# A change to a kernel

A Trainium2 kernel in raw Bass. Each change is traced through the code before it is run; then its result is given, and at the end why.

## The inputs

From the reference program:

~~~python
D_MODEL = 1024
BATCH = 1
SEQ = 256
DEPTH = 2
N_MEM = 256
D_MIX = D_MODEL
CONV_HEADS = 4
CONV_DIM = D_MIX // 4
CONV_WIDTH = 3
REC_HEADS = 4
REC_DIM = D_MIX // 2
REC_HEAD_DIM = REC_DIM // REC_HEADS
REC_EXPAND = 128
REC_FDIM = REC_HEADS * REC_EXPAND
CHUNK = 64
POOL_DIM = D_MIX - CONV_DIM - REC_DIM
POOL_WINDOWS = (2, 4, 8, 16)
POOL_GROUP = POOL_DIM // len(POOL_WINDOWS)
D_IN = 3 * CONV_DIM + 2 * REC_FDIM + 2 * REC_DIM + POOL_DIM
CA_HEADS = 4
CA_HEAD_DIM = D_MODEL // CA_HEADS
D_FF = 2816
ALPHA = (2.0 * DEPTH) ** 0.25
BETA = (8.0 * DEPTH) ** -0.25
LN_EPS = 1e-5
RMS_EPS = 1e-6
DEPTH_2 = 1
PLE_DIM = 256
LRU_WIDTH = D_MODEL
LRU_BLOCKS = 8
LRU_BLOCK = LRU_WIDTH // LRU_BLOCKS
CONV_WIDTH_2 = 4
LRU_C = 8.0
LRU_A_MIN = 0.9
LRU_A_MAX = 0.999
GLA_HEADS = 4
GLA_DK = D_MODEL // 2 // GLA_HEADS
GLA_DV = D_MODEL // GLA_HEADS
GLA_RANK = 16
GLA_TAU = 16.0
GLA_CHUNK = 64
N_EXPERTS = 32
TOP_K = 4
D_FF_2 = D_MODEL
SWIGLU_LIMIT = 7.0
SWIGLU_ALPHA = 1.702
def setup_inputs(seed=0):
    out = dict(first_inputs(seed))
    for name, value in second_inputs(seed + 1).items():
        if name != "x":
            out[name + "_2"] = value
    return out
def setup_inputs(seed=0):
    import zlib
    import numpy as np
    out = dict(_drawn_inputs(seed))
    spreads = {}
    factors = {'rec_norm_g': 4.74,
     'pool_scale': 3.691,
     'ln2_g_2': 8.66,
     'ln2_b_2': 8.146,
     'w_ple_gate_2': 23.656,
     'b_ple_gate_2': 200.0,
     'p_2': 5.97,
     'w_ple_2': 5.932}
    for name, (base, spread) in spreads.items():
        noise = np.random.default_rng([zlib.crc32(name.encode()), seed]).standard_normal(out[name].shape)
        drawn = base * np.exp(spread * noise) if base else spread * noise
        out[name] = __import__('jax').numpy.asarray(drawn.astype(out[name].dtype))
    for name, factor in factors.items():
        out[name] = (out[name] * factor).astype(out[name].dtype)
    return out
~~~

## The kernel

This version passes the check below. Parts that the changes do not touch are left out, as marked.

~~~python
from contextlib import ExitStack, contextmanager
import numpy as np
import concourse.bass as bass
from concourse import mybir
F32 = mybir.dt.float32
F32R = mybir.dt.float32r
U8 = mybir.dt.uint8
ALU = mybir.AluOpType
ACT = mybir.ActivationFunctionType
AX = mybir.AxisListType
P = 128
T = 256
TT = T // P
D = 1024
DT = D // P
# ... lines 16 to 19 left out
RING = 12
SLOT = 2048
# ... lines 22 to 26 left out
EXPERTS = 32
TOPK = 4
LIMIT = 7.0
CAP = 64
# ... lines 31 to 41 left out
WORK = 20804
HDH, HDL, MEMH = Q, PR, MEMT
WH, XH, XL, ML = 6, 9, 10, 11
LNP = {0: KT, 1: PR, 2: KT, 3: IG, "A": IG, "B": IG}
BDOWN, BUPROWS, ROUTER, BEFORE = 5120, TH + 1024, 20000, 20256
EXTRA = (XC, R, 1024, Y, V, IG)
SPARE = RING + len(EXTRA)
CELLS = (6, 7, 8, 9, 10, 11, 0, 1, 12, 13, 2, 3, 4, 5, 14, 15, 16, 17)
TURN = len(CELLS) // 6
TURNS = (EXPERTS - 2) // TURN
HEAD, LAST = 0, TURN + 1
PTOK, PTURN, PLE = AA, AA + 512, TH
# ... lines 54 to 59 stand in the diff
        self.old_place, self.old_per = None, None
        self.slots = {}
        self.iters = {}
    def turn(self):
        self.old_place, self.old_per = self.place, self.per
        self.place, self.per = {}, {}
class Line:
    def __init__(self, book, sem, key, unit=1):
        self.book, self.sem, self.key, self.unit = book, sem, key, unit
        self.n, self.loops = 0, []
    def add(self, name):
        self.n += 1
        assert (self.key, name) not in self.book.place, (self.key, name)
        self.book.place[self.key, name] = (self.n, tuple(self.loops))
        return self.sem
    def at(self, name, plus=0, **iters):
        if self.book.old_place is None:
            return 1
        n, loops = self.book.old_place[self.key, name]
        v = plus + n
        for loop in loops:
            per = self.book.old_per[self.key, loop]
            it = iters[loop] if loop in iters else self.book.iters[loop]
            if per and not (isinstance(it, int) and it == 0):
                v = v + it * per
        return v * self.unit
# ... lines 86 to 100 left out
class Fork:
# ... lines 102 to 105 left out
    def end(self, branch, offset):
        for i, ln in enumerate(self.lines):
            self.book.place[ln.key, (self.name, branch)] = (ln.n, ())
            if self.book.old_place is not None:
                ends = [self.book.old_place[ln.key, (self.name, b)][0] for b in ("few", "many")]
# ... lines 111 to 119 left out
    def level(self, branch, ln):
        mark = (self.name, "level")
        self.book.place[ln.key, mark + (branch,)] = (ln.n, ())
# ... lines 123 to 150 left out
def program(nc, book, a):
    book.iters = {}
    with ExitStack() as ctx:
# ... lines 154 to 157 left out
        with nc.sbuf_tensor("ring", [P, RING, SLOT], F32) as ring, nc.sbuf_tensor("work", [P, WORK], F32) as work:
# ... lines 159 to 162 left out
        work_halves, at = {}, 0
# ... lines 164 to 172 left out
        ident = sb("ident", [P, P])
        ones = sb("ones", [P, P])
# ... lines 175 to 192 left out
        ps = ctx.enter_context(nc.psum_tensor("ps", [P, 8, 512], F32))
        loaded = [line(f"loaded{s}", 16) for s in range(SPARE + 2)]
        used = [line(f"used{s}") for s in range(SPARE + 2)]
        emptied = [line(f"emptied{b}") for b in range(8)]
        pe_full = line("pe_full")
        act_done = line("act_done")
# ... lines 199 to 212 left out
        slot_of = book.slots
# ... lines 214 to 217 left out
        def w(off, size, shape=None, **kw):
            v = work[:, off:off + size]
            return v.rearrange(shape, **kw) if shape else v
# ... lines 221 to 231 left out
        x_both = x_halves[:].rearrange("p (k s t) -> p s k t", s=2, k=DT)
        xh, xl = x_both[:, 0, :, :], x_both[:, 1, :, :]
        mh = work_halves[MEMH][:].rearrange("p (k t) -> p k t", k=DT)
        ml = ring_halves[ML][:].rearrange("p (k t) -> p k t", k=DT)
# ... lines 236 to 241 left out
        def second_half(tile, name):
            if name in half_split:
                return tile.rearrange("p (k n) -> p k n", k=DT)[:, :, P:CH]
# ... lines 245 to 267 left out
                return [((("f1" if tag[0] == 0 else "f2"), tag[1]), "down", c) for c in (8, 9, 10)]
            if tag[0] in (1, 2):
                return [({1: "wo", 2: "co"}[tag[0]] + str(j), tag[1]) for j in (1, 2, 3)]
            return ["w2o1", "w2o2", "w2o3"]
        def before_ln(tag):
# ... lines 273 to 278 stand in the diff
            return ring[:, s, :] if s < RING else w(EXTRA[s - RING], SLOT)
        def weight(i, what, k):
            return ("moe", i, what, k)
        def split_gate(t, j):
            return j in ((1, 3), (1, 3, 0))[t]
        def gate_halves(tile, t):
            tok = slice(t * P, t * P + P)
            if t:
                return tile[:, :, tok]
            return tile.rearrange("p (a c k) t -> p a c k t", a=2, c=2)[:, :, 1, :, tok]
        def gate_high_free(eng, j):
            for what, n in (("u", DT), ("d", 4)):
                for k in range(n):
                    if slot_of.get(weight(LAST, what, k)) == GATE_HIGH[j]:
                        slot_used(eng, weight(LAST, what, k))
        gut = hT[:].rearrange("p k t -> p (k t)")
        rows_of = gut[:, 1024:1536]
        def slot_used(eng, name, plus=0, **iters):
            s = slot_of[name]
            eng.wait_ge(used[s].sem, used[s].at(name, plus + 1, **iters))
# ... lines 299 to 302 left out
        def _(sp):
            xin = a["x"].rearrange("a (t p) n -> p (a t) n", p=P)
            sp.dma_start(ident[:], a["c_ident"]).then_inc(x_in[0].add("ident"), 16)
            for t in range(TT):
                sp.dma_start(h[:, t, :], xin[:, t, :]).then_inc(x_in[t].add("x"), 16)
            pos, size = [0], [WH]
            def load(name, src, shape, part=P, **kw):
                s = pos[0] % size[0]
                pos[0] += 1
                used[s].add(name)
                loaded[s].add(name)
                slot_of[name] = s
                n = 1
                for x in src.shape[1:]:
                    n *= x
                dst = ring[0:part, s, 0:n]
                if shape:
                    dst = dst.rearrange(shape, **kw)
                sp.wait_ge(used[s].sem, used[s].at(name))
                sp.dma_start(dst, src).then_inc(loaded[s].sem, 16)
            def load_pair(name, second, src):
                n = pos[0] % len(CELLS)
                pos[0] += 2
                s, s2 = CELLS[n], CELLS[n + 1]
                loaded[s].add(name)
                for x, i in ((name, s), (second, s2)):
                    used[i].add(x)
                    slot_of[x] = i
                    sp.wait_ge(used[i].sem, used[i].at(x))
                    plain(sp)
                if s < RING:
                    sp.dma_start(ring[:, s:s + 2, :].rearrange("p s n -> p (s n)"), src).then_inc(loaded[s].sem, 16)
                    return
                if s == RING:
                    sp.wait_ge(dve_done.sem, dve_done.at(("y", "g", 3)))
                elif s == RING + 2:
                    slot_used(sp, "w2o3")
                else:
                    sp.wait_ge(h_ready.sem, h_ready.at(("h", ("A",))))
                    sp.wait_ge(dve_done.sem, dve_done.at("rows"))
                    sp.wait_ge(pe_full.sem, pe_full.at(("ple", 1, 1)))
                lo, step = EXTRA[s - RING], EXTRA[s2 - RING] - EXTRA[s - RING]
# ... lines 345 to 350 stand in the diff
                    used[i].add(x)
                    slot_of[x] = i
                sp.dma_start(spare[:], src.rearrange("p (s n) -> p s n", s=2)).then_inc(loaded[SPARE].sem, 16)
            def columns(wt, c0):
                return wt.rearrange("(k p) n -> p k n", p=P)[:, :, c0:c0 + CH]
            def rows(wt, k0, n=2):
                return wt.rearrange("(k p) n -> p k n", p=P)[:, k0:k0 + n, :]
            def ln_params(tag, g, b, i=0):
                at = LNP[tag[0]]
                sp.wait_ge(h_ready.sem, h_ready.at(("h", before_ln(tag))))
                for half, x in enumerate((g, b)):
                    sp.dma_start(w(at + half * D, D), x[i:i + 1, :].to_broadcast([P, D]))\
                        .then_inc(lnp_in.add((tag, half)), 16)
            def params():
                sp.dma_start(cnt[:], a["c_cnt"]).then_inc(prm.add("cnt"), 16)
                sp.dma_start(brout[:], a["b_router_2"]).then_inc(prm.add("brout"), 16)
                def row(name, b, at):
                    src = a[name]
                    flat = {1: "a -> a", 2: "a n -> (a n)", 3: "a b n -> (a b n)"}[len(src.shape)]
                    v = src.rearrange(flat).rearrange("(r n) -> r n", n=P)
                    sp.dma_start(work[at:at + v.shape[0], Y + b * P:Y + b * P + P], v)\
                        .then_inc(prm.add(("row", name)), 16)
                for b, group in enumerate((COLS1, COLS2)):
                    at = 0
                    for nm, n in group:
                        row(nm, b, at)
                        at += n
                for nm, at in COLS_EVEN_ODD.items():
                    sp.dma_start(work[at:at + 4, Y + 384:Y + 640], a[nm].rearrange("a (k n) -> (a k) n", n=CH))\
                        .then_inc(prm.add(("row", nm)), 16)
                row("ln2_g_2", 2, 0)
                row("ln2_b_2", 2, 8)
                sp.wait_ge(dve_done.sem, dve_done.at("zeros"))
                pool_w = a["pool_w"].rearrange("l g c d -> c (l g) d")
                for L in range(LAYERS):
                    for g in range(4):
                        lo = 64 * (g % 2)
                        sp.dma_start(wpool[lo:lo + 64, L, g // 2, lo:lo + 64], pool_w[:, L * 4 + g, :])\
                            .then_inc(prm.add("all" if (L, g) == (LAYERS - 1, 3) else ("wpool", L, g)), 16)
            lng, lnb = (a[x].rearrange("l j n -> (l j) n") for x in ("ln_g", "ln_b"))
            def ffn(tag, wg, wu, wd):
# ... lines 392 to 395 left out
                def gate(c):
                    load((tag, "gate", c), g[:, L, :, c * CH:c * CH + CH], "p (k n) -> p k n", k=DT)
                def up(c):
                    load((tag, "up", c), u[:, L, :, c * CH:c * CH + CH], "p (k n) -> p k n", k=DT)
# ... lines 400 to 458 left out
            load("glr", win2.rearrange("(k p) n -> p k n", p=P)[:, :, 5120:5136], "p (k n) -> p k n", k=DT)
# ... lines 460 to 468 left out
            load("glg", a["gla_w_gate_2"].rearrange("a r n -> (a r) n"), None, part=16)
# ... lines 470 to 492 left out
            wup = a["w_up_2"].rearrange("a e (k p r) n -> p (a e) k (r n)", p=P, r=2)
            wdn = a["w_down_2"].rearrange("a e (j p r) n -> p (a e) j (r n)", p=P, r=4)
# ... lines 495 to 499 left out
            load_spare(weight(HEAD, "d", 2), weight(HEAD, "d", 3), wdn[:, 0, 1, :])
            def bias_loads(dst, name):
                src = a["b_down_2"].rearrange("a e n -> (a e) n")
                for g in range(4):
                    sp.dma_start(dst[32 * g:32 * g + 32], src[:, 512 * (g % 2):512 * (g % 2) + 512])\
                        .then_inc(bias_in.add((name, g) if g < 3 else name), 16)
            def expert_up(i, e):
                for k in range(0, DT, 2):
                    load_pair(weight(i, "u", k), weight(i, "u", k + 1), wup[:, e, k // 2, :])
            def expert_down(i, e, js=(0, 2)):
                for j in js:
                    load_pair(weight(i, "d", j), weight(i, "d", j + 1), wdn[:, e, j // 2, :])
            def expert(i, e):
                expert_up(i, e)
                expert_down(i, e)
            pos[0] = 0
            slot_used(sp, "ma3")
            expert_up(HEAD, 0)
            expert_down(HEAD, 0, (0,))
            bias_loads(work[:, BDOWN:BDOWN + 512], "bdown")
            with counted(book, sp, "e", TURNS, loaded + used) as e:
                for i in range(1, LAST):
# ... lines 522 to 528 stand in the diff
            for j in (1, 3, 0, 2):
                load(f"pg{j}", rows(wpg, 2 * j), "p (k n) -> p k n", k=2)
            s = pos[0] % RING
            used[s].add("last norm")
            slot_of["last norm"] = s
            sp.wait_ge(used[s].sem, used[s].at("last norm"))
            for i, x in enumerate(("ln2_g_2", "ln2_b_2")):
                sp.dma_start(ring[:, s, i * D:i * D + D], a[x][0:1, :].to_broadcast([P, D]))\
                    .then_inc(loaded[s].add("last norm" if i else "last norm scale"), 16)
            out = a["out"].rearrange("a (t p) n -> p (a t) n", p=P)
            for t, lo, n in PARTS:
                sp.wait_ge(dve_done.sem, dve_done.at(("out", t, lo, "few")))
                sp.dma_start(out[:, t, lo:lo + n], h[:, t, lo:lo + n]).then_inc(out_done.add((t, lo)), 16)
            sp.wait_ge(out_done.sem, 16 * len(PARTS))
        @block.tensor
        def _(pe):
            for s in range(SPARE + 2):
                pe.sem_inc(used[s].sem, 1)
# ... lines 547 to 553 left out
            def arrived(name, plus=0):
                s = slot_of[name]
                pe.wait_ge(loaded[s].sem, loaded[s].at(name, plus))
                return s
            def release(mm, name):
                mm.then_inc(used[slot_of[name]].sem, 1)
            def full(mm, name):
                mm.then_inc(pe_full.add(name), 1)
            def column_strip(name, bank, pt, xhigh=xh, xlow=xl):
                high, low = high_of(name), ring_halves[slot_of[name]]
                for k in range(DT):
                    o = k * CH + pt * P
                    for n, (wt, x) in enumerate(((high, xhigh), (high, xlow), (low, xhigh))):
                        mm = pe.matmul(ps[:, bank, pt * T:pt * T + T], wt[:, o:o + P], x[:, k, :],
                                       start=(k == 0 and n == 0), stop=(k == DT - 1 and n == 2))
                return mm
            def by_columns(name, bank, xhigh=xh, xlow=xl):
                open_bank(bank, name)
                pe.wait_ge(lo_done.sem, lo_done.at(name))
                for pt in range(2):
                    mm = column_strip(name, bank, pt, xhigh, xlow)
                release(mm, name)
            def by_columns_wide(name, banks):
# ... lines 577 to 579 left out
                high, low = high_of(name), ring_halves[slot_of[name]]
                for pt, b in enumerate(banks):
                    for k in range(DT):
                        o = k * CH + pt * P
                        parts = [(high, ps[:, b, :], x_both[:, :, k, :]), (low, ps[:, b, 0:T], xh[:, k, :])]
                        for n, (wt, out, x) in enumerate(parts if k < DT - 1 else parts[::-1]):
                            mm = pe.matmul(out, wt[:, o:o + P], x, start=(k == 0 and n == 0),
                                           stop=(k == DT - 1 and n == 1))
                release(mm, name)
            def rows_part(name, lhs, kk, t, start=False, stop=False, halves_of=(0, 1)):
                high, low = high_of(name), ring_halves[slot_of[name]]
# ... lines 591 to 629 left out
            def tail(tag, parts):
                def last_part(name, lhs, t):
# ... lines 632 to 780 left out
            def mix(L):
# ... lines 782 to 796 left out
                for j in range(2):
# ... lines 798 to 800 left out
                    for t in range(TT):
                        if j == 0:
                            open_bank(4 + t, ("ri", L))
                        for k in range(4):
                            tok = slice(t * P, t * P + P)
# ... lines 806 to 1053 left out
            for o, terms in ((64, [(ones[:], chosen[0]), (ones[:], chosen[1])]), (0, [(before, chosen[0])]),
                             (32, [(ones[:], chosen[0]), (before, chosen[1])])):
                for i, (lhs, rhs) in enumerate(terms):
                    mm = pe.matmul(ps[:, 0, o:o + 32], lhs, rhs, start=(i == 0), stop=(i == len(terms) - 1))
            full(mm, "pos")
# ... lines 1059 to 1061 left out
            full(pe.transpose(ps[:, 1, 0:P], w(GATES4, P), ident[:]), "gT")
# ... lines 1063 to 1076 left out
            def whole_rows(name, lhs, is_first, is_last, here=False):
                s = slot_of[name] if here else arrived(name)
                for kk in range(2):
                    for t in range(TT):
                        for half in range(2):
                            mm = pe.matmul(ps[:, 4 + 2 * t + half, :], lhs(kk, t),
                                           cell(s)[:, kk * D + half * 512:kk * D + half * 512 + 512],
                                           start=(is_first and kk == 0), stop=(is_last and kk == 1))
                mm.then_inc(used[s].sem, 1)
# ... lines 1086 to 1092 left out
            def combine(name):
                for t in range(TT):
                    for half in range(2):
                        lo = half * CAP
                        mm = pe.matmul(ps[:, 4 + 2 * t + half, :], work[lo:lo + CAP, GGT + t * P:GGT + t * P + P],
                                       work[lo:lo + CAP, YS:YS + 512], start=False, stop=False,
                                       skip_group_check=True)
                        if name == "end few":
                            full(mm, (name, t, half))
                if name != "end few":
                    full(mm, name)
            def few():
                def last_biases():
                    evacuated(1, "gT")
                    pe.wait_ge(bias_in.sem, bias_in.at("last"))
                    for t in range(TT):
                        for half in range(2):
                            pe.matmul(ps[:, 4 + 2 * t + half, :], group(work, t, half)[:, GT:GT + P],
                                      group(spare, t, half)[:, 0, 0:512], start=False, stop=False,
                                      skip_group_check=True)
                def gate_up(ph):
                    for x in range(2):
                        open_bank(x, (ph, "gu", x))
                    def gate_up_half(k, x):
                        s = slot_of[weight(ph, "u", k)]
                        for lo, c0 in ((0, 0), (CAP, D)):
                            mm = pe.matmul(ps[lo:lo + CAP, x, :], work[:, XG + k * CAP:XG + k * CAP + CAP],
# ... lines 1120 to 1138 stand in the diff
                            elif k == DT - 1:
                                full(mm, (ph, "gu", 0))
                def combine_last():
                    pe.wait_ge(emptied[3].sem, emptied[3].at((TURN, "y"), 1, few=TURNS - 1))
                    pe.wait_ge(emptied[2].sem, emptied[2].at((TURN, "GT"), 1, few=TURNS - 1))
                    combine((LAST, "back"))
                def rows_turned(name, turned_name):
                    evacuated(2, name)
                    open_bank(0, turned_name)
                    for b in range(4):
                        mm = pe.transpose(ps[:, 0, b * P:b * P + P],
                                          rows_of[:, bass.ds(CH * (b // 2) + b % 2, P, step=2)], ident[:])
                    full(mm, turned_name)
                def turned(ph, x):
                    pe.wait_ge(emptied[x].sem, emptied[x].at((ph, "gu", x), 1))
                    emptied[x].add((ph, "gut", x))
                    for f in range(4):
                        mm = pe.transpose(ps[:, x, f * P:f * P + P],
                                          gut[:, bass.ds(512 * x + f, P, step=4)], ident[:])
                    full(mm, (ph, "gut", x))
                def gates_turned(ph):
                    open_bank(2, (ph, "GT"))
                    if ph == LAST:
                        pe.wait_ge(dve_done.sem, dve_done.at("last gates"))
                    for t in range(TT):
                        mm = pe.transpose(ps[:, 2, t * P:t * P + P], work[:, GG + t * P:GG + t * P + P], ident[:])
                    full(mm, (ph, "GT"))
                def down(ph):
                    open_bank(3, (ph, "y"))
                    for j in range(4):
# ... lines 1169 to 1175 stand in the diff
                                mm = pe.matmul(ps[half * CAP:half * CAP + CAP, 3, :],
                                               work[:, ACTS + f * CAP:ACTS + f * CAP + CAP],
                                               cell(s)[:, kk * D + half * 512:kk * D + half * 512 + 512],
                                               start=(f == 0), stop=(f == DT - 1))
# ... lines 1180 to 1187 stand in the diff
                    turned(ph, 1)
                    if ph == HEAD:
                        for b in range(4, 8):
# ... lines 1191 to 1201 stand in the diff
                pe.wait_ge(dve_done.sem, dve_done.at("rows in"))
                with counted(book, pe, "few", TURNS, emptied + [pe_full], "e"):
                    for i in range(1, LAST):
                        expert(i)
                expert(LAST)
# ... lines 1207 to 1214 stand in the diff
                        open_bank(bank, (ph, "all", what, j))
                        for pt in range(2):
# ... lines 1217 to 1223 stand in the diff
                                if (j, what, pt) == (3, "u", 1):
                                    mm.then_inc(used[s].sem, 1)
                        if (j, what) != (3, "u"):
                            full(mm, (ph, "all", what, j))
                def down(ph, j):
# ... lines 1229 to 1235 stand in the diff
                    open_acc((ph, "moe"))
                    down(ph, 0)
                    gate_up(ph, 2)
                    down(ph, 1)
                    gate_up(ph, 3)
                    down(ph, 2)
                    down(ph, 3)
                expert_biases()
                expert(HEAD)
                with counted(book, pe, "many", TURNS, emptied + [pe_full], "e"):
                    for i in range(1, LAST):
                        expert(i)
                expert(LAST)
                for t in range(TT):
                    for half in range(2):
                        b = 4 + 2 * t + half
                        open_bank(b, "summed")
# ... lines 1253 to 1266 stand in the diff
                s = slot_of[f"pg{j}"]
                for kk in range(2):
                    k, tok, strip_ = 2 * j + kk, slice(t * P, t * P + P), slice(kk * D + lo, kk * D + lo + n)
                    if split_gate(t, j):
                        high, low = ring_halves[GATE_HIGH[j]], ring_halves[s]
                        terms = [(xh, high), (xl, high), (xh, low)]
# ... lines 1273 to 1280 stand in the diff
                def last_turn(t):
                    b = t_bank(last, t)
                    for x in range(2):
                        open_bank(b + x, ("T", last, t))
                        if branch == "many":
                            pe.wait_ge(dve_done.sem, dve_done.at(("hn" if x else "hn half", last, t)))
                        for k in range(4):
                            mm = pe.transpose(ps[:, b + x, k * P:k * P + P], hn[:, t, strip(last, 4 * x + k)], ident[:])
                        full(mm, ("T half", last, t, x))
                def turned_part(t, j):
                    if j in (0, 2):
                        line = dve_done if j else act_done
                        pe.wait_ge(line.sem, line.at(("turned", last, t, j)))
                    else:
                        b = t_bank(last, t) + j // 2
                        evacuated(b, ("T", last, t))
                def low_made(j):
                    pe.wait_ge(dve_done.sem, dve_done.at(("pg low", j, branch)))
# ... lines 1299 to 1304 stand in the diff
                    for half in range(2):
                        mm = gate_part(half, j, False)
# ... lines 1307 to 1313 stand in the diff
                    for half in range(2):
                        mm = gate_part(half, j, j == 3)
                full(mm, ("pg", 0, branch))
                split_turned(1)
                for b in (2, 3, 4):
# ... lines 1319 to 1322 left out
                    full(mm, ("pg", b, branch))
# ... lines 1324 to 1331 left out
            with pe.If(n < CAP + 1):
                few()
                gate_projection("few")
# ... lines 1335 to 1340 left out
        def _(act):
            def done(ins, name):
                ins.then_inc(act_done.add(name), 1)
            def mine(name):
                act.wait_ge(act_done.sem, act_done.at(name))
            def copy_out(bank, dst, src=None):
                nc.scalar.copy(dst, ps[:, bank, :] if src is None else src).then_inc(emptied[bank].sem, 1)
# ... lines 1348 to 1351 left out
            def high(name):
                s = slot_of[name]
                act.wait_ge(loaded[s].sem, loaded[s].at(name))
                nc.scalar.copy(second_half(high_of(name)[:], name), second_half(ring[:, s, :], name))\
# ... lines 1356 to 1361 left out
            def evac_T(tag, t, gname=None, i=None):
                pe_group(("T", tag, t))
                b = t_bank(tag, t)
                tok = slice(t * P, t * P + P)
                if gname is None:
                    copy_out(b, hT[:, 0:4, tok], ps[:, b, :].rearrange("p (k t) -> p k t", k=4))
                    return
                for k in range(4):
                    ins = nc.scalar.activation(hT[:, k, tok], ps[:, b, k * P:k * P + P], ACT.Identity,
                                               bias=col(gname[1], i + k), scale=col(gname[0], i + k))
                ins.then_inc(emptied[b].sem, 1)
            def x_high(tag, t):
# ... lines 1374 to 1376 left out
                tok = slice(t * P, t * P + P)
# ... lines 1378 to 1472 left out
            def mix(L):
# ... lines 1474 to 1510 left out
                nc.scalar.activation(work[:, Y + 512:Y + 1024], ps[:, 0, :], ACT.Sigmoid).then_inc(emptied[0].sem, 1)
# ... lines 1512 to 1514 left out
                nc.scalar.activation(work[:, Y + 1024:Y + 1536], ps[:, 1, :], ACT.Sigmoid).then_inc(emptied[1].sem, 1)
# ... lines 1516 to 1539 left out
            def cross_attention(L):
# ... lines 1541 to 1552 left out
                def turned(hd, bank):
                    pe_group(("pT", hd, L))
                    copy_out(bank, w(FK + 512 * (hd % 2), 512))
# ... lines 1556 to 1673 left out
            for j in range(4):
# ... lines 1675 to 1679 left out
                nc.scalar.activation(work[:, TH + 512 * (j % 2):TH + 512 * (j % 2) + 512], ps[:, j % 2, :],
                                     ACT.Sigmoid).then_inc(emptied[j % 2].sem, 1)
# ... lines 1682 to 1719 left out
            def few():
# ... lines 1721 to 1724 left out
                def expert(ph):
                    pe_group((ph, "gu", 0))
                    copy_out(0, gut[:, 0:512])
                    slot_used(act, weight(ph, "u", DT - 1))
                    copy_out(1, gut[:, 512:1024])
                    if ph != LAST:
                        pe_group((ph, "xg"))
                        copy_out(2, rows_of)
                    for x in range(2):
                        act.wait_ge(dve_done.sem, dve_done.at((ph, "gh", x)))
                        done(nc.scalar.activation(w(SG + 256 * x, 256), w(GH + 256 * x, 256), ACT.Sigmoid,
                                                  scale=SIG_ALPHA), (ph, "sig", x))
                    if ph != LAST:
                        columns_back((ph, "xgt"))
                    pe_group((ph, "GT"))
                    nc.scalar.copy(w(GGT, 256), ps[:, 2, 0:256]).then_inc(emptied[2].sem, 1)
                    slot_used(act, weight(ph, "d", 3))
                    copy_out(3, w(YS, 512))
# ... lines 1743 to 1746 left out
                expert(HEAD)
                with counted(book, act, "few", TURNS, [act_done], "e"):
                    for i in range(1, LAST):
                        expert(i)
                expert(LAST)
            def many():
                def expert(ph):
                    for j in range(4):
                        act.wait_ge(emptied[2 * (j % 2)].sem, emptied[2 * (j % 2)].at((ph, "all", "g", j), 1))
                        done(nc.scalar.activation(w(SG, 512), w(GH, 512), ACT.Sigmoid, scale=SIG_ALPHA), (ph, "sg", j))
                pe_group("xg0")
                act.sem_inc(emptied[2].sem, 1)
                expert(HEAD)
                with counted(book, act, "many", TURNS, [act_done], "e"):
                    for i in range(1, LAST):
                        expert(i)
                expert(LAST)
            def gated(branch):
                last = ("B", branch)
                def evac_last(t):
                    pe_group(("T half", last, t, 0))
                    b = t_bank(last, t)
                    tok = slice(t * P, t * P + P)
                    for k in range(4):
                        ins = nc.scalar.activation(hT[:, k, tok], ps[:, b, k * P:k * P + P], ACT.Identity,
                                                   bias=col("ln2_b_2", k), scale=col("ln2_g_2", k))
                        if k == 1:
                            done(ins, ("turned", last, t, 0))
                    ins.then_inc(emptied[b].sem, 1)
                def pg_high(j):
                    s = slot_of[f"pg{j}"]
                    gate_high_free(act, j)
                    act.wait_ge(loaded[s].sem, loaded[s].at(f"pg{j}"))
                    done(nc.scalar.copy(ring_halves[GATE_HIGH[j]][:], ring[:, s, :]), ("pg high", j, branch))
# ... lines 1781 to 1784 left out
                def turned_high(t):
                    for b in range(2):
                        bank_empty(t_bank(last, t) + b, ("T", last, t))
                    done(nc.scalar.copy(gate_halves(xh, t), gate_halves(hT, t)), ("gate high", t, branch))
# ... lines 1789 to 1792 left out
                turned_high(0)
                pg_high(3)
                pg_high(0)
                rows_std(1)
                evac_last(1)
                turned_high(1)
# ... lines 1799 to 1805 stand in the diff
            n = act.value_load(most[0:1, 0:1])
            with act.If(n < CAP + 1):
                few()
                gated("few")
                fork.close()
# ... lines 1811 to 1814 left out
            act.wait_ge(out_done.sem, 16 * len(PARTS))
        @block.vector
        def _(dve):
            v = nc.vector
            links = [0]
            def done(ins, name):
                ins.then_inc(dve_done.add(name), 1)
# ... lines 1822 to 1834 left out
            def low(name):
                s = slot_of[name]
                dve.wait_ge(hi_done.sem, hi_done.at(name))
                v.tensor_tensor(second_half(ring_halves[s][:], name), second_half(ring[:, s, :], name),
# ... lines 1839 to 1844 left out
            def evac_T(tag, t, gname=None, i=None):
                pe_group(("T", tag, t))
                b = t_bank(tag, t) + 1
                tok = slice(t * P, t * P + P)
                if gname is None:
                    v.tensor_copy(hT[:, 4:8, tok], ps[:, b, :].rearrange("p (k t) -> p k t", k=4))\
                        .then_inc(emptied[b].sem, 1)
                    return
                for k in range(4):
                    ins = v.tensor_scalar(hT[:, 4 + k, tok], ps[:, b, k * P:k * P + P], col(gname[0], i + 4 + k),
                                          col(gname[1], i + 4 + k), ALU.mult, ALU.add)
                ins.then_inc(emptied[b].sem, 1)
            def x_low(tag, t):
                tok = slice(t * P, t * P + P)
                act_event(("xhigh", tag, t))
                done(v.tensor_tensor(xl[:, :, tok], hT[:, :, tok], xh[:, :, tok].bitcast(F32), ALU.subtract),
# ... lines 1861 to 1902 left out
            def ffn(tag):
                opening = tag == ("f1", 0)
                def high_side(what, c):
                    act_event(("low side", what, tag, c))
                    at, b = (FQ, 2) if what == "gate" else (FK, 0)
                    for pt in range(2):
                        x = w(at + 512 * (c % 2) + pt * T, T)
                        v.tensor_tensor(x, x, ps[:, b + pt, 0:T], ALU.add).then_inc(emptied[b + pt].sem, 1)
# ... lines 1911 to 1940 left out
                for c in range(1, 11):
# ... lines 1942 to 1948 left out
                    if opening and c == 4:
                        s = slot_of["mask"]
                        dve.wait_ge(loaded[s].sem, loaded[s].at("mask"))
                        v.tensor_copy(mask[:].rearrange("p l t -> p (l t)"), ring[:, s, 0:1024])\
                            .then_inc(used[s].sem, 1)
# ... lines 1954 to 2302 left out
            def select(i, name):
                for t in range(TT):
                    pos, chosen, _ = of_expert(i, t)
# ... lines 2306 to 2308 left out
            def few():
                def expert(ph, e):
                    dve.wait_ge(pe_full.sem, pe_full.at((ph, "gut", 0), -1))
                    for t in range(TT):
                        pos, _, gate = of_expert(e, t)
                        ins = v.tensor_scalar(w(GG + t * P, P), w(IOTA, P), pos, gate, ALU.is_equal, ALU.mult)
                    if ph == LAST:
                        done(ins, "last gates")
                    else:
                        select(e + 1, (ph, "sel"))
                    for x in range(2):
                        pe_group((ph, "gut", x))
                        bg, bu = (at_expert(e * 16, BUP + o + 4 * x, 4).rearrange("p (f o) -> p f o", o=1)
                                  .broadcast_to([P, 4, CAP]) for o in (0, 8))
                        gh, uh = (w(o + 256 * x, 256) for o in (GH, UH))
                        tiles = lambda ap: ap.rearrange("p (f c) -> p f c", f=4)
                        gu = ps[:, x, :].rearrange("p (f c) -> p f c", f=4)
                        link(v.tensor_tensor(tiles(gh), gu[:, :, 0:CAP], bg, ALU.add))
                        done(v.tensor_scalar(gh, gh, LIMIT, None, ALU.min), (ph, "gh", x))
                        v.tensor_tensor(tiles(uh), gu[:, :, CAP:P], bu, ALU.add).then_inc(emptied[x].sem, 1)
                        bank_empty(x, (ph, "gut", x))
                        link(v.tensor_scalar(uh, uh, LIMIT, -LIMIT, ALU.min, ALU.max))
                        link(v.scalar_tensor_tensor(out=uh, in0=uh, scalar=1.0, in1=gh, op0=ALU.add, op1=ALU.mult))
                        dve.wait_ge(act_done.sem, act_done.at((ph, "sig", x)))
                        done(v.tensor_tensor(w(ACTS + 256 * x, 256), uh, w(SG + 256 * x, 256), ALU.mult),
                             (ph, "acts", x))
# ... lines 2335 to 2346 left out
            def many():
# ... lines 2348 to 2375 left out
                def expert(ph, e):
                    for j in range(4):
                        swish(ph, e, j)
                    slot_used(dve, weight(ph, "d", 3))
                    for t in range(TT):
                        for half in range(2):
                            b = 4 + 2 * t + half
                            x = hn[:, t, half * 512:half * 512 + 512]
                            v.scalar_tensor_tensor(out=x, in0=ps[:, b, :], scalar=at_expert(e, GATES + 32 * t),
                                                   in1=x, op0=ALU.mult, op1=ALU.add).then_inc(emptied[b].sem, 1)
                    for b in range(4, 8):
                        bank_empty(b, (ph, "moe"))
# ... lines 2388 to 2392 left out
            def finish(branch):
# ... lines 2394 to 2442 left out
                def evac_last(t):
                    pe_group(("T half", last, t, 1))
                    b = t_bank(last, t) + 1
                    tok = slice(t * P, t * P + P)
# ... lines 2447 to 2476 left out
                dve.wait_ge(loaded[s].sem, loaded[s].at("last norm"))
# ... lines 2478 to 2502 left out
        def _(pool):
            g = nc.gpsimd
            def done(ins, name):
                ins.then_inc(pool_done.add(name), 1)
# ... lines 2507 to 2567 left out
ACTT, SGB = 3584, 11776
# ... lines 2569 to 2594 left out
    for _ in range(3):
# ... lines 2596 to 2603 left out
~~~

## The check

Each version is built for the chip and then run in the instruction-level simulator with its race detector on. The run must end, and the outputs must be finite and agree with the reference within bounds. A version can fail by a data race, a semaphore race, a deadlock, NaN or inf, wrong values, a read of memory that it has not written, or a refusal by the build. The simulator fills memory that was never written with NaN and refuses most reads of bytes that still belong to an earlier tile.

## Change 1, to the kernel above

~~~diff
--- before.py
+++ after.py
@@ -54,6 +54,7 @@
 FIRST_PAIR = WH
 GATE_FIRST, GATE_HIGH = 11, {1: 5, 3: 6, 0: 7}
 PARTS = ((0, 0, 512), (0, 512, 512), (1, 0, 512), (1, 512, 256), (1, 768, 256))
+PART_AT = ((0, 0), (1, 0), (2, 0), (3, 0), (3, 256))
 class Book:
     def __init__(self):
         self.place, self.per = {}, {}
@@ -273,6 +274,9 @@
             n, L = tag if len(tag) == 2 else (tag[0], 0)
             return {0: ("x",) if L == 0 else (3, L - 1), 1: (0, L), 2: (1, L), 3: (2, L), "A": (3, LAYERS - 1),
                     "B": ("A",)}[n]
+        def gate_sums(part):
+            b, at = PART_AT[part]
+            return ps[:, b, at:at + PARTS[part][2]]
         def cell(s):
             if s >= SPARE:
                 return spare[:, s - SPARE, :]
@@ -345,6 +349,14 @@
                 off = max(0, lo + 2 * step - WORK)
                 dst = w(lo - off, 2 * step, "p (s n) -> p s n", s=2)[:, :, off:off + SLOT]
                 sp.dma_start(dst, src.rearrange("p (s n) -> p s n", s=2)).then_inc(loaded[s].sem, 16)
+            def load_single(name, src):
+                s = CELLS[pos[0] % len(CELLS)]
+                pos[0] += 1
+                loaded[s].add(name)
+                used[s].add(name)
+                slot_of[name] = s
+                sp.wait_ge(used[s].sem, used[s].at(name))
+                sp.dma_start(cell(s), src).then_inc(loaded[s].sem, 16)
             def load_spare(name, second, src):
                 loaded[SPARE].add(name)
                 for x, i in ((name, SPARE), (second, SPARE + 1)):
@@ -522,7 +534,13 @@
                     expert(i, e * TURN + i)
             slot_used(sp, weight(HEAD, "d", 2))
             bias_loads(spare[:, 0, 0:512], "last")
-            expert(LAST, EXPERTS - 1)
+            for k in (0, 2, 4):
+                load_pair(weight(LAST, "u", k), weight(LAST, "u", k + 1), wup[:, EXPERTS - 1, k // 2, :])
+            for k in (6, 7):
+                load_single(weight(LAST, "u", k), wup[:, EXPERTS - 1, 3, SLOT * (k - 6):SLOT * (k - 5)])
+            expert_down(LAST, EXPERTS - 1, (0,))
+            for j in (2, 3):
+                load_single(weight(LAST, "d", j), wdn[:, EXPERTS - 1, 1, SLOT * (j - 2):SLOT * (j - 1)])
             pos[0], size[0] = GATE_FIRST, RING
             load("bpg", a["b_ple_gate_2"], None, part=1)
             wpg = a["w_ple_gate_2"].rearrange("a k n -> (a k) n")
@@ -1120,19 +1138,17 @@
                                            cell(s)[:, c0 + 512 * x:c0 + 512 * x + 512],
                                            start=(k == 0), stop=(k == DT - 1))
                         return mm
-                    for k in range(DT - 2):
-                        if (ph, k) == (LAST, 4):
+                    for k in range(DT - 2 if ph != LAST else DT - 1):
+                        if (ph, k) == (LAST, 2):
                             combine_last()
                         if k % 2 == 0:
                             arrived(weight(ph, "u", k))
                         for x in range(2):
                             mm = gate_up_half(k, x)
                         release(mm, weight(ph, "u", k))
-                    arrived(weight(ph, "u", DT - 2))
+                    arrived(weight(ph, "u", DT - 2 if ph != LAST else DT - 1))
                     for x in range(2):
-                        for k in (DT - 2, DT - 1):
-                            if (ph, x, k) == (LAST, 1, DT - 1):
-                                turned(LAST, 0)
+                        for k in (DT - 2, DT - 1) if ph != LAST else (DT - 1,):
                             mm = gate_up_half(k, x)
                             if x:
                                 release(mm, weight(ph, "u", k))
@@ -1169,7 +1185,7 @@
                         if j % 2 == 0:
                             pe.wait_ge(dve_done.sem, dve_done.at((ph, "acts", j // 2)))
                         name = weight(ph, "d", j)
-                        s = arrived(name) if j % 2 == 0 else slot_of[name]
+                        s = arrived(name) if j % 2 == 0 or (ph, j) == (LAST, 3) else slot_of[name]
                         for kk in range(2):
                             f = 2 * j + kk
                             for half in range(2):
@@ -1180,8 +1196,7 @@
                         mm.then_inc(used[s].sem, 1)
                 def expert(ph):
                     gate_up(ph)
-                    if ph != LAST:
-                        turned(ph, 0)
+                    turned(ph, 0)
                     if ph != LAST:
                         pe.wait_ge(sel_ready.sem, sel_ready.at((ph, "sel")))
                         gather_rows((ph, "xg"))
@@ -1191,11 +1206,11 @@
                             emptied[b].add("rows in")
                     elif ph != LAST:
                         combine((ph, "back"))
-                    else:
-                        last_biases()
                     if ph != LAST:
                         rows_turned((ph, "xg"), (ph, "xgt"))
                     gates_turned(ph)
+                    if ph == LAST:
+                        last_biases()
                     down(ph)
                 rows_turned("xg0", "xgt0")
                 expert(HEAD)
@@ -1207,8 +1222,10 @@
                 gate_bias("few", 0)
                 evacuated(3, (LAST, "y"))
                 combine("end few")
-                for b in (1, 2, 3):
-                    gate_bias("few", b)
+                gate_bias("few", 1)
+                gate_bias("few", 2)
+                for k in range(5):
+                    pe.matmul(ps[:, 3, 0:P], ident[:], ident[:], start=True, stop=True)
             def many():
                 def gate_up(ph, j):
                     for what, bank, c0 in (("g", 2 * (j % 2), 0), ("u", 2 * (j % 2) + 1, D)):
@@ -1217,7 +1234,7 @@
                             o = c0 + 512 * (j // 2) + 2 * (j % 2) + pt
                             for k in range(DT):
                                 s = slot_of[weight(ph, "u", k)]
-                                if (j, what, pt, k % 2) == (0, "g", 0, 0):
+                                if (j, what, pt) == (0, "g", 0) and (k % 2 == 0 or (ph, k) == (LAST, 7)):
                                     arrived(weight(ph, "u", k))
                                 mm = pe.matmul(ps[:, bank, pt * T:pt * T + T], cell(s)[:, bass.ds(o, P, step=4)],
                                                hT[:, k, :], start=(k == 0), stop=(k == DT - 1))
@@ -1229,7 +1246,7 @@
                     pe.wait_ge(dve_done.sem, dve_done.at((ph, "act", j)))
                     whole_rows(weight(ph, "d", j),
                                lambda kk, t: work[:, ACTT + (2 * j + kk) * T + t * P:ACTT + (2 * j + kk) * T + t * P + P],
-                               j == 0, j == 3, here=j % 2 == 1)
+                               j == 0, j == 3, here=j % 2 == 1 and (ph, j) != (LAST, 3))
                 def expert(ph):
                     gate_up(ph, 0)
                     gate_up(ph, 1)
@@ -1253,14 +1270,14 @@
                         mm = pe.matmul(ps[:, b, :], ident[:], hn[:, t, half * 512:half * 512 + 512],
                                        start=True, stop=True)
                         full(mm, ("end many", t, half))
-                for b in range(4):
+                for b in range(3):
                     gate_bias("many", b)
             def gate_bias(branch, b):
                 row = arrived("bpg")
                 open_bank(b, ("pg", branch))
-                t, lo, n = PARTS[b]
-                mm = pe.matmul(ps[:, b, 0:n], ones[0:1, :], ring[0:1, row, lo:lo + n], start=True, stop=False)
-                if b == 4:
+                _, lo, _ = PARTS[b]
+                mm = pe.matmul(ps[:, b, :], ones[0:1, :], ring[0:1, row, lo:lo + 512], start=True, stop=(b == 3))
+                if b == 3:
                     mm.then_inc(used[row].sem, 1)
             def gate_part(b, j, last_part):
                 t, lo, n = PARTS[b]
@@ -1273,8 +1290,9 @@
                     else:
                         terms = [(hT, ring[:, s, :])]
                     for i, (x, wt) in enumerate(terms):
-                        mm = pe.matmul(ps[:, b, 0:n], x[:, k, tok], wt[:, strip_], start=False,
-                                       stop=(last_part and kk == 1 and i == len(terms) - 1))
+                        mm = pe.matmul(gate_sums(b), x[:, k, tok], wt[:, strip_], start=False,
+                                       stop=(b > 2 or last_part and kk == 1 and i == len(terms) - 1),
+                                       skip_group_check=(b > 2))
                 return mm
             def gate_projection(branch):
                 last = ("B", branch)
@@ -1299,6 +1317,7 @@
                 def split_turned(t):
                     pe.wait_ge(dve_done.sem, dve_done.at(("gate low", t, branch)))
                 last_turn(0)
+                gate_bias(branch, 3)
                 for j in (0, 2):
                     turned_part(0, j)
                     arrived(f"pg{j}")
@@ -1307,7 +1326,6 @@
                     if j == 0:
                         full(mm, ("pg plain", branch))
                 last_turn(1)
-                gate_bias(branch, 4)
                 split_turned(0)
                 for j in (1, 3):
                     low_made(j)
@@ -1799,7 +1817,7 @@
                 nc.scalar.activation(small[:, 62:63], epsc[:, 0:1], ACT.Sigmoid)
                 for b, (t, lo, n) in enumerate(PARTS):
                     pe_group(("pg", b if t else 0, branch))
-                    done(nc.scalar.activation(w(SGB + t * D + lo, n), ps[:, b, 0:n], ACT.Sigmoid),
+                    done(nc.scalar.activation(w(SGB + t * D + lo, n), gate_sums(b), ACT.Sigmoid),
                          ("gate", t, lo, branch))
             act.wait_ge(dve_done.sem, dve_done.at("most"))
             fork = Fork(book, act, "experts", [act_done])
~~~

### Trace

1. The hunks in order.
- `PART_AT` and `gate_sums`: gate parts 3 and 4 move to bank 3, columns 0:256 and 256:512. Part 4 leaves bank 4.
- `load_single`: one cell per DMA, with its own `loaded[s]` and `used[s]` entries.
- SP: the last expert loads u0..u5 as pairs, u6 and u7 singly, d0/d1 as a pair, d2 and d3 singly.
- `few.gate_up`: for LAST the loop runs k = 0..6, `combine_last()` moves from k = 4 to k = 2, the tail handles only k = 7, and the inner `turned(LAST, 0)` goes.
- `few.down`: `arrived` is added for (LAST, 3).
- `few.expert`: `turned(ph, 0)` runs for every phase; `last_biases()` moves after `gates_turned`.
- End of `few`: biases for banks 1 and 2 only, then five matmuls into `ps[:, 3, 0:P]`.
- `many`: `arrived` for u7 and d3 of LAST; biases for banks 0..2.
- `gate_bias`: 512 columns, `stop` and the `used[row]` release at b == 3.
- `gate_part` and the ACT sigmoid use `gate_sums`.
- `gate_projection`: `gate_bias(branch, 3)` follows `last_turn(0)`; `gate_bias(branch, 4)` goes.

2. Cells of the last expert. `TURN` = 3, `TURNS` = 10, `LAST` = 4. HEAD takes positions 0..9. The loop body as built adds 3 × 12 = 36, which gives 46, and 46 mod 18 = 10. So u0..u5 sit in cells 2, 3, 4, 5, 14, 15, u6 in 16, u7 in 17, d0/d1 in 6, 7, d2 in 8, d3 in 9. Those are the cells the pairs had. The position advances by 6 + 2 + 2 + 2 = 12, so d0/d1 still start on an even position. `src` for k = 7 is columns 2048:4096 of `wup[:, 31, 3, :]`, the second half of the pair row, and `cell(17)` is `w(IG, SLOT)`.

3. Does `load_single` lose the extra waits that `load_pair` makes for cells at or above `RING`? Those waits (`("h", ("A",))`, `"rows"`, `("ple", 1, 1)`) have fixed values, and SP executes them in the loop for the same cells 16/17 and again for the pair 14/15 just before. SP has passed them before it issues u6. The reader of the previous weight is covered by `sp.wait_ge(used[s].sem, used[s].at(name))`. The address differs in form: the pair path builds `dst` from `lo`, `step` and `off`, landing at `EXTRA[s]` and `EXTRA[s2]`, the offsets PE reads through `cell(s)`.

4. Semaphore counts. `loaded[17]` and `loaded[9]` each gain one entry for LAST. Does a later count shift wrongly? `loaded[9]` has earlier single loads at most, and `at` returns place × 16, which the one new DMA supplies. `used[s]` gets one `add` per name as before, and each weight is released once: u0..u6 in the loop, u7 in the tail under `if x`. In `few`, k = 6 is even and waits by `arrived`; u7 waits at `arrived(weight(ph, "u", DT - 1))`; d2 by j % 2 == 0, d3 by the new clause. `many` waits at k = 7 and passes `here=False` for d3. All four new DMAs have a waiting reader in both branches.

5. `gate_up(LAST)` order. After k = 6: x = 0, k = 7 stops bank 0 and signals `(ph, "gu", 0)` through `elif k == DT - 1`; x = 1, k = 7 releases u7. Then `turned(4, 0)` waits for `emptied[0]`, which ACT gives after `pe_group((ph, "gu", 0))`. The order of `pe_full` names is unchanged: back, gu 0, gut 0, gut 1, GT. DVE's `at((ph, "gut", 0), -1)` is still the gu 0 signal. `combine_last` at k = 2 keeps its two waits on `emptied[3]` and `emptied[2]`, which depend only on the previous expert, so no cycle arises from the earlier place.

6. `last_biases` after `gates_turned`. It keeps `evacuated(1, "gT")` and the `bias_in` wait, accumulates into banks 4..7 with `start=False`, and `combine("end few")` still follows it on PE. The Trainium skill, PSUM — Partial Sum Buffer, states that matmuls start and complete in program order, so the end-few signals cover it.

7. The five matmuls into `ps[:, 3, 0:P]`. Who last reads bank 3? ACT's `copy_out(3, w(YS, 512))` for LAST, and PE has passed `evacuated(3, (LAST, "y"))` before `combine("end few")`. The fp32 `ident` operands and a 128-column output are legal. They carry no increment, so `emptied[3]` counts are untouched. Their result is overwritten by the later bias matmul, which has `start=True` over all 512 columns.

8. Bank 3 as a shared sum. `PARTS[3]` has lo = 512, so the bias covers ring columns 512:1024: part 3 gets 512:768 at columns 0:256, part 4 gets 768:1024 at 256:512, matching `PART_AT`. The same page states that a start matmul sets the written bits of its columns, and all later matmuls have `start=False`, so both parts add onto the bias. The values come out right. `used[row]` still gets one increment, and bias 3 is now the last reader of the row. Moving it behind `last_turn(0)` raises the question whether `t_bank(last, 0)` includes bank 3; `t_bank` is left out. `open_bank(3, ...)` waits on `emptied[3]` in any case.

9. PE writes against ACT reads in bank 3. PE runs `for b in (2, 3, 4):` and ends each with `full(mm, ("pg", b, branch))`; the loop's inner lines are left out, but the sums go through `gate_part`, hence `gate_sums(b)`. Trip b = 3: matmuls into bank 3 columns 0:256, then the signal. ACT passes `pe_group(("pg", 3, branch))` and reads `ps[:, 3, 0:256]`. Trip b = 4: PE issues its matmuls into `ps[:, 3, 256:512]`, all 128 partitions, directly after the signal. Is there a wait on `act_done` for `("gate", 1, 512, branch)` before them? The diff adds none, and before the change part 4 had bank 4, so no such wait was needed. ACT's read of part 3 and PE's writes of part 4 are therefore unordered, in one bank and the same quadrants.

10. Do disjoint columns save it? The Trainium skill, PSUM — Partial Sum Buffer, states that two engines on one bank × quadrant collide even at different addresses, TensorE write against ScalarE read included, and that the guard must be by bank × quadrant. The separate signals for b = 3 and b = 4 exist so that the sigmoid overlaps the next part, and that overlap is now a same-bank access. `skip_group_check=(b > 2)` concerns group flags and orders nothing.

11. Remaining places. No SBUF space is added. The dropped `open_bank(4, ...)` removes one `emptied[4]` entry; the final sigmoids increment only `act_done`, so no printed increment is left unmatched.

12. Weighing. The loads, counts and reordered expert steps close on printed lines. The one fault found is in step 9: ACT reading bank 3 while PE accumulates part 4 in the same bank, with no semaphore between them on any schedule, in either branch. The byte ranges are disjoint, so a check that tracked bytes alone would let it through with right values. The forecast is a PSUM bank conflict reported as a data race near the end of the run.

Verdict before the run: it fails with a data race (chance of passing: 30 in 100).

### Result

The version failed with a data race.

~~~text
PsumBankConflict: PSUM bank conflict (core 0): Activation READ(ps) and the earlier PE WRITE(ps) both use PSUM bank 3, partitions 0-31, and nothing orders them: the earlier instruction is PE instruction #10565 and engine Activation is only synchronized with PE instructions through #10546.
Prior Instruction I-10741 :  PE Matmult out=[dt.float32@ps_set+1792:[[4096, 128], [1, 256]]] in=[dt.float32@ring_set+6912:[[24576, 128], [1, 256]], dt.float32@hT_set+1152:[[2048, 128], [1, 128]]] start_tensor_calc=False stop_tensor_calc=True tile_size=(128, 128) tile_position=(0, 0) 
Current Instruction I-13702 : ACT Activation wait:S[pe_full]>=394 out=[dt.float32@work_set+13312:[[20804, 128], [1, 256]]] in=[dt.float32@ps_set+1536:[[4096, 128], [1, 256]], 0, 1, 0] func=ActivationFunctionType.Sigmoid  update:S[act_done]++1
~~~

## Trying a fix

Step 9 found it: PE #10565 writes part 4 at ps+1792, while ACT, synchronized only through #10546 by pe_full>=394, reads part 3 at ps+1536, also bank 3. A repair that keeps both parts in bank 3 must order them; delaying ACT until ("pg", 4, branch) leaves PE's loop unstalled.

~~~diff
--- before.py
+++ after.py
@@ -1817,5 +1817,5 @@
                 nc.scalar.activation(small[:, 62:63], epsc[:, 0:1], ACT.Sigmoid)
                 for b, (t, lo, n) in enumerate(PARTS):
-                    pe_group(("pg", b if t else 0, branch))
+                    pe_group(("pg", (0, 0, 2, 4, 4)[b], branch))
                     done(nc.scalar.activation(w(SGB + t * D + lo, n), gate_sums(b), ACT.Sigmoid),
                          ("gate", t, lo, branch))
~~~

ACT now reads either half of bank 3 only after part 4's signal, PE's last printed write there, in both branches. No increment is added or lost; pe_full from part 3 is ordered before the counted one. PE's printed lines need no part 3 sigmoid before part 4, so a deadlock is unlikely. Left-out lines of the loop and of DVE's finish could still hide a second fault, but most of the run was already past. Chance of passing: 88 in 100.

The patched version passed the check.

The run confirms that one order between the part 4 matmuls and the part 3 sigmoid is enough for the check; the patched version was not run on a chip. The patch cures the fault and keeps both parts in bank 3, but gives up the overlap of that sigmoid with part 4. Instead, PE could wait for `("gate", 1, 512, branch)` at the top of trip b = 4; that order gives up the same overlap and was not run.

## Why change 1 failed

The rule stands in the Trainium skill, PSUM — Partial Sum Buffer: two engines on one bank × quadrant at once collide even at disjoint columns. On a chip an overlap raises `PSUM_COLLISION` and the reader mostly gets wrong data (not run here).

Before the change the same loops were safe because `ps[:, b, 0:n]` gave each part its own bank, so one signal per part was enough.

The trace in hindsight. Steps 9 and 10 decided it; step 9 inferred the left-out body of the `(2, 3, 4)` loop from `gate_part`, and the message bears it out.

Step 1 is false in one point: part 3 already had bank 3, columns 0:256, so only part 4 moves.

Step 3 is false in one point: of the extra waits, `load_pair` makes only `slot_used(sp, "w2o3")` for the pair 14/15, not the three that step 3 names. Its conclusion stands because SP passes those three for cells 16/17 in the loop.

Step 4 ("earlier single loads at most") and step 8 (`t_bank`, `open_bank`) rested partly on left-out lines; step 11 guessed at `emptied[4]`. The result settles the doubt of step 12: the checker tracks banks, not bytes alone.

The patched version keeps the shared bank, the single loads, the reordering, the five matmuls and the moved `gate_bias(branch, 3)`, so the check finds no fault there.

To carry over. When a change packs two matmul outputs into disjoint columns of one PSUM bank, check that the reader of the first waits for the last PE write to that bank × quadrant, or that PE waits for the read; where the two share a quadrant, a signal per part alone no longer suffices.
